# A change to a kernel

A Trainium2 kernel in Tile. Each change is traced through the code before it is run; then its result is given, and at the end why.

## The inputs

From the reference program:

~~~python
D_MODEL = 1024
BATCH = 1
SEQ = 256
DEPTH = 2
GRID_W = 64
D_MIX = D_MODEL
GROUP_W = D_MIX // 4
HEAD_DIM = 64
CONV_A_WIDTH = 31
GQA_HEADS = GROUP_W // HEAD_DIM
GQA_KV_HEADS = 2
CHUNK = 128
SGU_GROUPS = GROUP_W // HEAD_DIM
SGU_GROUP_DIM = GROUP_W // SGU_GROUPS
MLA_HEADS = GROUP_W // HEAD_DIM
MLA_Q_LORA = 3 * D_MODEL // 16
MLA_KV_LORA = D_MODEL // 8
MLA_NOPE = 64
MLA_ROPE = 32
MLA_V = GROUP_W // MLA_HEADS
Q_BLOCK = 128
ROPE_THETA = 10000.0
D_FF = 2816
FFN_CONV_WIDTH = 3
DEEPNORM_ALPHA = (2 * DEPTH) ** 0.25
DEEPNORM_BETA = (8 * DEPTH) ** -0.25
LN_EPS = 1e-5
RMS_EPS = 1e-6
SPLIT_SIZES = (2 * GROUP_W,
               GQA_HEADS * HEAD_DIM,
               GQA_KV_HEADS * HEAD_DIM,
               GQA_KV_HEADS * HEAD_DIM,
               2 * GROUP_W,
               MLA_Q_LORA,
               MLA_KV_LORA,
               MLA_ROPE)
D_IN_PROJ = sum(SPLIT_SIZES)
FFN_RESIDUAL = 0.5
SSD_HEADS = 16
SSD_HEAD_DIM = 64
SSD_GROUPS = 2
BLOCK = 128
def setup_inputs(seed=0):
    out = dict(first_inputs(seed))
    for name, value in second_inputs(seed + 1).items():
        if name != "x":
            out[name + "_2"] = value
    return out
def setup_inputs(seed=0):
    import zlib
    import numpy as np
    out = dict(_drawn_inputs(seed))
    spreads = {}
    factors = {'conv_a_b': 6.826,
     'ln_a_g': 8.0,
     'ln_a_b': 8.0,
     'qk_norm_q': 8.0,
     'qk_norm_k': 8.0,
     'sgu_ln_g': 8.0,
     'sgu_ln_b': 8.0,
     'sgu_b': 8.0,
     'mla_q_norm': 8.0,
     'mla_kv_norm': 8.0,
     'ffn_conv_b': 5.047,
     'mem_norm_2': 7.318,
     'mem_knorm_2': 8.0,
     'ssd_conv_b_2': 3.876,
     'attn_bqkv_2': 4.558,
     'attn_qnorm_2': 7.924,
     'attn_knorm_2': 8.0,
     'attn_sinks_2': 117.503,
     'attn_bo_2': 4.145,
     'xattn_norm_2': 8.0,
     'xattn_qnorm_2': 8.0}
    for name, (base, spread) in spreads.items():
        noise = np.random.default_rng([zlib.crc32(name.encode()), seed]).standard_normal(out[name].shape)
        drawn = base * np.exp(spread * noise) if base else spread * noise
        out[name] = __import__('jax').numpy.asarray(drawn.astype(out[name].dtype))
    for name, factor in factors.items():
        out[name] = (out[name] * factor).astype(out[name].dtype)
    return out
~~~

## The kernel

This version passes the check below. Parts that the changes do not touch are left out, as marked.

~~~python
import math
from contextlib import ExitStack
import numpy as np
import concourse.bass as bass
import concourse.tile as tile
from concourse import mybir
F32 = mybir.dt.float32
F32R = mybir.dt.float32r
AF = mybir.ActivationFunctionType
ALU = mybir.AluOpType
AX = mybir.AxisListType
PSUM = bass.MemoryType.PSUM
P = 128
T = 256
D = 1024
DFF = 2816
NBLK = DFF // P
ALPHA = 4 ** 0.25
LN_EPS = 1e-5
# ... lines 20 to 26 stand in the diff
SWA = "q2 q0 q3 q4 a0 q1 a2 a1 q5 a3 a4 o0 a6 a7 a5 o2 o3 o4 o5 o7 o6 o1"
XA = "q2 Q2 q0 Q0 t2 q1 Q1 t0 q3 s2 t1 Q3 s0 T2 s1 b2 t3 T0 c2 s3 b0 T1 o4 b1 c0 T3 o6 b3 c1 o0 c3 o1 o2 o3 o5 o7"
LATE_RMS, LATE_LN, LATE_BOTH = (10600, 10600), (12400, 0), (18500, 1)
HIGH = 48
XOFF = (48, 48, 0, 48, 0, 0, 48, 48, 0, 0, 48, 48, 0)
WIN_A, WIN_D, WIN_Q, WIN_SV, WIN_U = 0, 4096, 6912, 11008, 13056
BR1 = dict(g6=(0, 384), gcq=(384, 576), gckv=(576, 704), svg=(704, 960), svb=(960, 1216))
BR1_N = 1216
BR_SSD = dict(dtb=(0, 16), alog=(16, 32), dsk=(32, 48))
BR_SWA = dict(gq=(0, 64), gk=(64, 128), sink=(128, 144))
CK = dict(ident=(0, 128), triu=(128, 256), neg=(256, 384), cb=(384, 512), sb=(512, 640),
          cd=(640, 704), sd=(704, 768), corr=(768, 832))
# ... lines 39 to 47 left out
class Kern:
    def __init__(self, tc, ctx, a, out):
# ... lines 50 to 54 left out
        self.wraw = sb("wraw", 3)
        self.whi = sb("whi", 4)
        self.wlo = sb("wlo", 4)
        self.wk = sb("wk", 2)
        self.ps = ctx.enter_context(tc.tile_pool(name="ps", bufs=2, space=PSUM))
# ... lines 60 to 63 left out
        for t in range(2):
            x = self.cp.tile([P, D], F32, name=f"x{t}")
            nc.sync.dma_start(out=x, in_=a["x"][t * P:(t + 1) * P, :])
            self.x.append(x)
# ... lines 68 to 76 left out
    def c(self, n, lo=0, hi=None):
        s, e = CK[n]
        return self.ck[:, s + lo:(e if hi is None else s + hi)]
    def p1(self, n, i):
        s, e = PP[n]
        return self.pp[:, s + i:s + i + 1]
    def bank(self, tag, shape, bufs=None):
        return self.ps.tile(shape, F32, name=tag, tag=tag, bufs=bufs or {"acc": 4, "up": 2, "tr": 2}[tag])
    def load(self, src, n, cut=CUT):
        nc = self.nc
        k = src.shape[0]
        r = self.wraw.tile([P, 2048], F32, name="wr", tag="wr")[:k, :n]
        nc.sync.dma_start(out=r, in_=src)
        h = self.whi.tile([P, 2048 + 64], F32R, name="wh", tag="wh")[:k, HIGH:HIGH + n]
        l = self.wlo.tile([P, 2048], F32R, name="wl", tag="wl")[:k, :n]
        for c in range(0, n, cut):
            s = slice(c, min(n, c + cut))
# ... lines 94 to 96 left out
    def shifted(self, pool, k, name, bufs=1, by=HIGH):
# ... lines 98 to 105 left out
    def defer(self, key, cols, fn):
        if cols:
            self.pending.append([key, cols, fn])
        else:
            fn()
    def settle(self, key):
        for p in [p for p in self.pending if p[0] == key]:
            self.pending.remove(p)
            with self.tc.issue_after(self.last):
                p[2]()
    def passed(self, cols):
# ... lines 117 to 119 left out
        for p in due:
            self.pending.remove(p)
            with self.tc.issue_after(self.last):
                self.fence = p[2](), 30
    def product(self, *args, **kw):
        if self.fence is None:
            m = self.nc.tensor.matmul(*args, **kw)
        else:
            ins, n = self.fence
            self.fence = (ins, n - 1) if n > 1 else None
            with self.tc.issue_after(ins):
                m = self.nc.tensor.matmul(*args, **kw)
        self.last = m.ins
        return m
    def mm3(self, out, sh, sl, mh, ml, first, last):
# ... lines 135 to 137 left out
        mm(out, sl, mh, start=False, stop=last)
        self.passed(3 * math.prod(mh.shape[1:]))
    def mmb(self, out, t, wp, c0, c1, part=range(8)):
        self.settle(("x", t))
        xh, xl = self.xT
        s = slice(t * P, (t + 1) * P)
# ... lines 144 to 164 left out
    def rstd(self, ss, n, scale, eps):
# ... lines 166 to 168 left out
        nc.vector.tensor_scalar(out=v, in0=ss, scalar1=scale, scalar2=eps, op0=ALU.mult, op1=ALU.add)
        nc.gpsimd.tensor_tensor(out=r, in0=v, in1=self.mh[:, 0:1].to_broadcast([P, n]), op=ALU.pow)
        return r
    def gain(self, src, pool=None):
        g = (pool or self.wk).tile([P, D], F32, name="gb", tag="gb", bufs=2)
        self.nc.sync.dma_start(out=g, in_=src.to_broadcast([P, D]))
# ... lines 175 to 191 left out
    def transposes(self, src, n, dst_h, dst_l, w=P, rows=P):
        pt = self.bank("tr", [P, 4, P])
        for k in range(n):
            last = self.nc.tensor.transpose(pt[:w, k, :], src[:, k * w:(k + 1) * w], self.ident)
        self.split(pt[:w, :n, :], dst_h, dst_l)
        return last.ins
    def to_xT(self, src, n, t):
        s = slice(t * P, (t + 1) * P)
        return self.transposes(src, 4, self.xT[0][:, n * 4:n * 4 + 4, s], self.xT[1][:, n * 4:n * 4 + 4, s])
    def norm_ln(self, t, g, b, xT=True, late=(0, 0)):
        nc, x = self.nc, self.x[t]
        m, r = self.ln_stats(x, D)
        for n in range(2):
            s = slice(n * 512, (n + 1) * 512)
            nc.vector.scalar_tensor_tensor(out=x[:, s], in0=x[:, s], scalar=m, in1=g[:, s], op0=ALU.subtract, op1=ALU.mult)
            nc.vector.scalar_tensor_tensor(out=x[:, s], in0=x[:, s], scalar=r, in1=b[:, s], op0=ALU.mult, op1=ALU.add)
            if xT:
                self.defer(("x", t), late[t], lambda n=n, s=s: self.to_xT(x[:, s], n, t))
    def norm_rms(self, t, g, src=None, late=LATE_RMS):
# ... lines 211 to 216 left out
        r = self.rstd(ss[:, 2:3], 1, 1.0 / D, RMS_EPS)
        for n in range(2):
            s = slice(n * 512, (n + 1) * 512)
            xn = self.wk.tile([P, 512], F32, name="xn", tag="xn", bufs=2)
            nc.vector.scalar_tensor_tensor(out=xn, in0=x[:, s], scalar=r[:, 0:1], in1=g[:, s], op0=ALU.mult, op1=ALU.mult)
            self.defer(("x", t), late[t], lambda n=n, xn=xn: self.to_xT(xn, n, t))
    def projector(self, wsrc, nk):
        acc = [[self.bank("acc", [P, 512]) for n in range(2)] for t in range(2)]
        w, cnt = {}, [0, 0]
        def piece(j, oh, ol, kb, tiles=(0, 1)):
# ... lines 227 to 229 left out
            for t in tiles:
                s = slice(t * P, (t + 1) * P)
                first, last = cnt[t] == 0, cnt[t] == nk - 1
                cnt[t] += 1
                for n in range(2):
                    c = slice(n * 512, (n + 1) * 512)
                    for k in range(2):
                        self.mm3(acc[t][n], oh[:, kb + k, s], ol[:, kb + k, s], wh[:, k, c], wl[:, k, c],
                                 first and k == 0, last and k == 1)
        return piece, acc
    def project(self, oh, ol, wsrc, order, early, fin):
        piece, acc = self.projector(wsrc, len(order))
        for j in order[:early]:
            piece(j, oh, ol, 2 * j)
        for t in range(2):
            for j in order[early:]:
                piece(j, oh, ol, 2 * j, (t,))
            fin(t, acc[t])
    def residual(self, t, acc, mode):
        nc = self.nc
        for n in range(2):
            x = self.x[t][:, n * 512:(n + 1) * 512]
            if mode == "alpha":
                nc.vector.scalar_tensor_tensor(out=x, in0=x, scalar=ALPHA, in1=acc[n], op0=ALU.mult, op1=ALU.add)
            elif mode == "half":
                nc.vector.scalar_tensor_tensor(out=x, in0=acc[n], scalar=0.5, in1=x, op0=ALU.mult, op1=ALU.add)
            else:
                nc.vector.tensor_tensor(out=x, in0=acc[n], in1=x, op=ALU.add)
    def finisher(self, mode, post, last=False):
        def fin(t, acc):
            self.residual(t, acc, mode)
            if t == 0 and not last:
# ... lines 262 to 264 left out
    def ffn(self, wi, wo, conv, fin, nj=11, tail=3, nf=2, between=None):
        nc, tc = self.nc, self.tc
        with tc.tile_pool(name="ffn", bufs=2) as fp:
            G = {}
# ... lines 269 to 275 left out
            def evac(b, pu):
                j, bb = b // 2, b % 2
                if bb == 0:
                    G[j] = (self.shifted(fp, 2, "gh", tail),
                            fp.tile([P, 2, T], F32R, name="gl", tag="gl", bufs=tail))
                if conv is None:
                    gate, upv = pu[:, 0], pu[:, 1]
                else:
                    y = fp.tile([P, 2, T], F32, name="y", tag="y", bufs=2)
                    for h in range(2):
                        ch = conv * 44 + h * 22 + b
                        w = lambda i: self.p1("fcw", ch * 3 + i)
                        nc.scalar.activation(out=y[:, h], in_=pu[:, h], func=AF.Identity, scale=w(1), bias=self.p1("fcb", ch))
                        nc.vector.scalar_tensor_tensor(out=y[:, h, 1:], in0=pu[:, h, :T - 1], scalar=w(0), in1=y[:, h, 1:], op0=ALU.mult, op1=ALU.add)
                        nc.vector.scalar_tensor_tensor(out=y[:, h, :T - 1], in0=pu[:, h, 1:], scalar=w(2), in1=y[:, h, :T - 1], op0=ALU.mult, op1=ALU.add)
                    gate, upv = y[:, 0], y[:, 1]
                sg = fp.tile([P, T], F32, name="sg", tag="sg", bufs=2)
                nc.scalar.activation(out=sg, in_=gate, func=AF.Silu)
                g = fp.tile([P, T], F32, name="g", tag="g", bufs=2)
                nc.vector.tensor_tensor(out=g, in0=sg, in1=upv, op=ALU.mult)
                self.split(g, G[j][0][:, bb], G[j][1][:, bb])
            def first():
                ws = [self.loadk(wi[:, b * 2048:(b + 1) * 2048], 8, 256) for b in range(nf)]
                us = {}
                pus = [self.bank("acc", [P, 2, T]) for b in range(nf)]
                for t in range(2):
                    for b in range(nf):
                        pt = self.bank("up", [P, 512])
# ... lines 304 to 316 left out
            def up(b):
                w = self.loadk(wi[:, b * 2048:(b + 1) * 2048], 8, 256, 1024 if b > 5 else CUT)
                pu = [self.bank(tag, [P, 2, T]) for tag in ("up", "tr")]
# ... lines 320 to 323 left out
            acc = [[self.bank("acc", [P, 512]) for n in range(2)] for t in range(2)]
# ... lines 325 to 327 left out
            def down(j, t):
                gh, gl = G[j]
                wh, wl = WD[j]
                s = slice(t * P, (t + 1) * P)
                for n in range(2):
                    c = slice(n * 512, (n + 1) * 512)
                    for k in range(2):
                        self.mm3(acc[t][n], gh[:, k, s], gl[:, k, s], wh[:, k, c], wl[:, k, c], j == 0 and k == 0, j == nj - 1 and k == 1)
            for j in range(1, nj):
                for b in (2 * j, 2 * j + 1):
                    if b >= nf:
                        up(b)
# ... lines 340 to 345 left out
            for t in range(2):
                for j in range(nj - tail, nj):
                    down(j, t)
                fin(t, acc[t])
    def softmax(self, sp, sc, nh, w, scale, ri):
        nc = self.nc
        st = sp.tile([P, 4, 2], F32, name="sm", tag="sm", bufs=4)
        nc.vector.reduce_max(out=st[:, 0, :nh], in_=sc[:, :nh, :w], axis=AX.X)
        nc.vector.tensor_scalar(out=st[:, 1, :nh], in0=st[:, 0, :nh], scalar1=-scale, scalar2=None, op0=ALU.mult)
        pr = sp.tile([P, 2, T], F32, name="pr", tag="w2", bufs=6)
        for h in range(nh):
            nc.scalar.activation(out=pr[:, h, :w], in_=sc[:, h, :w], func=AF.Exp, scale=scale, bias=st[:, 1, h:h + 1], accum_out=st[:, 2, h:h + 1])
        nc.vector.reciprocal(out=ri, in_=st[:, 2, :nh])
        return pr
    def rope(self, sp, src, nh, q, C, S, out):
# ... lines 361 to 368 left out
        t5 = bc(S).rearrange("p n (a b q) -> p n a b q", a=2, b=2)
# ... lines 370 to 372 left out
    def mixer1(self, l, fin):
# ... lines 374 to 376 left out
        with tc.tile_pool(name="mx", bufs=1) as sp:
# ... lines 378 to 380 left out
            sgw = sp.tile([P, 4, P], F32, name="sgw", tag="sgw")
            nc.scalar.dma_start(out=sgw, in_=a["sgu_w"][l])
            sgb = sp.tile([P, 2, P], F32, name="sgb", tag="sgb")
            for h in range(2):
                nc.scalar.dma_start(out=sgb[h * 64:(h + 1) * 64], in_=a["sgu_b"][l, h:h + 1].to_broadcast([64, 2, P]))
            oh = self.shifted(sp, 8, "oh")
            ol = sp.tile([P, 8, T], F32R, name="ol", tag="ol")
            aT = sp.tile([P, 2, T + 30], F32, name="aT", tag="aT")
# ... lines 389 to 400 stand in the diff
                nc.scalar.copy(aT[:, :, 15 + t * P:15 + (t + 1) * P], pt[:, :2, :])
            ca = sp.tile([P, 2, T], F32, name="ca", tag="w2", bufs=6)
            taps = [(b, k) for k in range(31) for b in range(2)]
            def conv(n):
                for b, k in taps[:n]:
                    w = self.p1("caw", (l * 2 + b) * 31 + k)
                    if k == 0:
                        nc.vector.tensor_scalar(out=ca[:, b], in0=aT[:, b, 0:T], scalar1=w, scalar2=self.p1("cab", l * 2 + b), op0=ALU.mult, op1=ALU.add)
                    else:
                        nc.vector.scalar_tensor_tensor(out=ca[:, b], in0=aT[:, b, k:k + T], scalar=w, in1=ca[:, b], op0=ALU.mult, op1=ALU.add)
# ... lines 411 to 417 stand in the diff
                    for b in range(2):
                        tr(pt[:, b, :], ca[:, b, ts_], self.ident)
                    pv = pt[:, :2, :].rearrange("p a b -> p (a b)")
# ... lines 421 to 426 stand in the diff
                    for b in range(2):
                        nc.scalar.activation(out=oa[:, b, ts_], in_=pt2[:, b, :], func=AF.Silu, scale=self.p1("lag", l * 2 + b), bias=self.p1("lab", l * 2 + b))
                    self.split(oa[:, :, ts_], oh[:, 0:2, ts_], ol[:, 0:2, ts_])
            qTd = sp.tile([96, 4, T], F32, name="qTd", tag="qTd")
            kTd = sp.tile([96, 4, T], F32, name="kTd", tag="kTd")
            vd = [sp.tile([P, 4, 64], F32, name=f"vd{t}", tag=f"vd{t}") for t in range(2)]
            wl = {}
            def latent(t):
                if t == 0:
                    wl["D"] = [self.loadk(win[:, WIN_D + i * 1408:WIN_D + (i + 1) * 1408], 4, 352) for i in range(2)]
                pd = self.bank("acc", [P, 512])
                self.mmb(pd[:, :352], t, wl["D"], 0, 352)
                self.settle(("x", 1))
                ss = sp.tile([P, 2], F32, name="ssd", tag="ssd", bufs=2)
                jk = sp.tile([P, 384], F32, name="jk1", tag="w15", bufs=6)
                nc.scalar.activation(out=jk[:, :192], in_=pd[:, :192], func=AF.Square, scale=192 ** -0.5, accum_out=ss[:, 0:1])
                nc.scalar.activation(out=jk[:, 192:320], in_=pd[:, 192:320], func=AF.Square, scale=128 ** -0.5, accum_out=ss[:, 1:2])
                r = self.rstd(ss, 2, 1.0, RMS_EPS)
                cn = sp.tile([P, 320], F32, name="cn", tag="w15", bufs=6)
                nc.vector.scalar_tensor_tensor(out=cn[:, :192], in0=pd[:, :192], scalar=r[:, 0:1], in1=bro("gcq"), op0=ALU.mult, op1=ALU.mult)
                nc.vector.scalar_tensor_tensor(out=cn[:, 192:], in0=pd[:, 192:320], scalar=r[:, 1:2], in1=bro("gckv"), op0=ALU.mult, op1=ALU.mult)
# ... lines 448 to 465 stand in the diff
                self.mm3(pk, ch[:, 2, :], cl[:, 2, :], *wl["ukv"], True, True)
                qf = sp.tile([P, 4, 96], F32, name="qf", tag="w15", bufs=6)
                kf = sp.tile([P, 4, 96], F32, name="kf", tag="w15", bufs=6)
                q3 = pq[:, :384].rearrange("p (n w) -> p n w", n=4)
                k3 = pk.rearrange("p (n w) -> p n w", n=4)
                nc.scalar.copy(qf[:, :, :64], q3[:, :, :64])
                self.rope(sp, q3[:, :, 64:], 4, 8, cd, sd, qf[:, :, 64:])
# ... lines 473 to 478 stand in the diff
                        tr(pt[:96, h, :], f[:, h, :], self.ident)
                    nc.scalar.copy(dst[:, :, t * P:(t + 1) * P], pt[:96])
            qkT = sp.tile([P, 3, T], F32, name="qkT", tag="qkT")
            vb = [sp.tile([P, P], F32, name=f"vb{t}", tag=f"vb{t}") for t in range(2)]
            def grouped(t):
                if t == 0:
                    wl["Q"] = [self.loadk(win[:, WIN_Q + i * 2048:WIN_Q + (i + 1) * 2048], 4, 512) for i in range(2)]
                pq = self.bank("acc", [P, 512])
                self.mmb(pq, t, wl["Q"], 0, 512)
                jk = sp.tile([P, 384], F32, name="jk1", tag="w15", bufs=6)
                nc.scalar.activation(out=jk, in_=pq[:, :384], func=AF.Square)
                ss = sp.tile([P, 6], F32, name="ssq", tag="ssq", bufs=2)
                nc.vector.reduce_sum(out=ss, in_=jk.rearrange("p (n w) -> p n w", n=6), axis=AX.X)
                r = self.rstd(ss, 6, 1.0 / 64, RMS_EPS)
                xn = sp.tile([P, 6, 64], F32, name="xq", tag="w15", bufs=6)
                nc.vector.tensor_tensor(out=xn, in0=pq[:, :384].rearrange("p (n w) -> p n w", n=6), in1=bro("g6").rearrange("p (n w) -> p n w", n=6), op=ALU.mult)
                nc.scalar.copy(vb[t], pq[:, 384:])
# ... lines 496 to 535 stand in the diff
                    wl["S"] = self.loadk(win[:, WIN_SV:WIN_SV + 2048], 8, 256)
                pv = self.bank("acc", [P, 512])
                self.mmb(pv[:, :256], t, [wl["S"]], 0, 256)
                sv = sp.tile([P, 256], F32, name=f"sv{t}", tag="w1", bufs=6)
                nc.scalar.activation(out=sv, in_=pv[:, :256], func=AF.Gelu_apprx_tanh)
                m, r = self.ln_stats(sv, 256)
                nc.vector.scalar_tensor_tensor(out=sv, in0=sv, scalar=m, in1=bro("svg"), op0=ALU.subtract, op1=ALU.mult)
                nc.vector.scalar_tensor_tensor(out=sv, in0=sv, scalar=r, in1=bro("svb"), op0=ALU.mult, op1=ALU.add)
                svn[t] = sv
            uT = sp.tile([P, 2, T], F32, name="uT", tag="w2", bufs=6)
            def gated_u():
                wU = self.loadk(win[:, WIN_U:WIN_U + 2048], 8, 256)
                pu = self.bank("up", [P, 2, T])
                for b in range(2):
                    self.mma(pu[:, b], [wU], b * P)
                nc.scalar.activation(out=uT, in_=pu, func=AF.Gelu_apprx_tanh)
            def spatial():
                pc = self.bank("up", [P, 2, T])
                oc = sp.tile([P, 2, T], F32, name="oc", tag="w2", bufs=6)
                for t in range(2):
                    ts_ = slice(t * P, (t + 1) * P)
                    for g in range(4):
                        nc.tensor.matmul(pc[(g % 2) * 64:(g % 2) * 64 + 64, g // 2, ts_], svn[t][:, g * 64:(g + 1) * 64], sgw[:, g, :], start=True, stop=True)
# ... lines 559 to 574 stand in the diff
                fin(t, proj[1][t])
    def memory(self):
        nc, tc, a = self.nc, self.tc, self.a
        self.memk = self.dr.tile([P, 8, T], F32, name="memk")
        self.memv = self.dr.tile([P, 2, D], F32, name="memv")
        with tc.tile_pool(name="mem", bufs=1) as sp:
            g = self.gain(a["mem_norm_2"])
            gk = sp.tile([P, T], F32, name="gk")
            nc.sync.dma_start(out=gk, in_=a["mem_knorm_2"].to_broadcast([P, T]))
            self.new_xT()
            for t in range(2):
                m = sp.tile([P, D], F32, name=f"m{t}")
                nc.sync.dma_start(out=m, in_=a["mem"][t * P:(t + 1) * P, :])
                self.norm_rms(t, g, src=m, late=(0, 0))
            for n in range(4):
                w = [self.loadk(a["mem_wkv"][:, n * 4096 + i * 2048:n * 4096 + (i + 1) * 2048], 4, 512) for i in range(2)]
                for t in range(2):
                    pm = self.bank("acc", [P, 512])
                    self.mmb(pm, t, w, 0, 512)
                    v = sp.tile([P, 512], F32, name="mv", tag="mv", bufs=3)
                    if n < 2:
                        ss = sp.tile([P, 2], F32, name="ms", tag="ms", bufs=2)
                        for h in range(2):
                            nc.scalar.activation(out=v[:, h * T:(h + 1) * T], in_=pm[:, h * T:(h + 1) * T], func=AF.Square, scale=1.0 / 16, accum_out=ss[:, h:h + 1])
# ... lines 599 to 604 left out
                        kt = sp.tile([P, 4, P], F32, name="kt", tag="kt", bufs=2)
                        nc.scalar.copy(kt, pt)
                        nc.scalar.dma_start(out=self.memk[:, n * 4:n * 4 + 4, t * P:(t + 1) * P], in_=kt)
# ... lines 608 to 610 left out
    def xattn(self, i_, fin):
        nc, tc, a = self.nc, self.tc, self.a
        with tc.tile_pool(name="xa", bufs=1) as sp:
# ... lines 614 to 617 left out
            oh = self.shifted(sp, 8, "oh")
            ol = sp.tile([P, 8, T], F32R, name="ol")
            wq = a["xattn_wq"][i_]
            w = {}
            def query_a(i):
# ... lines 623 to 625 left out
                held["p", i] = self.bank("acc", [P, 512])
                self.mmb(held["p", i], t, w[n], 0, 512, range(4))
            def query(i):
                t, n = i % 2, i // 2
                pq = held.pop(("p", i))
                self.mmb(pq, t, w[n], 0, 512, range(4, 8))
                ss = sp.tile([P, 2], F32, name="xs", tag="xs", bufs=2)
                qn = sp.tile([P, 512], F32, name="qn", tag="qn", bufs=2)
                for h in range(2):
                    nc.scalar.activation(out=qn[:, h * T:(h + 1) * T], in_=pq[:, h * T:(h + 1) * T], func=AF.Square, scale=1.0 / 16, accum_out=ss[:, h:h + 1])
                r = self.rstd(ss, 2, 1.0, RMS_EPS)
                for h in range(2):
                    nc.vector.scalar_tensor_tensor(out=qn[:, h * T:(h + 1) * T], in0=pq[:, h * T:(h + 1) * T], scalar=r[:, h:h + 1], in1=gq, op0=ALU.mult, op1=ALU.mult)
                held["q", i] = qn
            def query_t(i):
                t, n = i % 2, i // 2
                ts_ = slice(t * P, (t + 1) * P)
                self.transposes(held.pop(("q", i)), 4, qh[:, n * 4:n * 4 + 4, ts_], ql[:, n * 4:n * 4 + 4, ts_])
            kv, held = [], {}
            def scores(i):
                t, n = i % 2, i // 2
                if not kv:
                    kv.append(self.loadk(self.memk.rearrange("p a b -> p (a b)"), 8, T))
                    kv.append(self.loadk(self.memv.rearrange("p a b -> p (a b)"), 2, D))
                mk = kv[0]
                ts_ = slice(t * P, (t + 1) * P)
                sc = self.bank("up", [P, 2, T])
                for h in range(2):
                    for k in range(2):
                        b = n * 4 + h * 2 + k
                        self.mm3(sc[:, h], qh[:, b, ts_], ql[:, b, ts_], mk[0][:, b, :], mk[1][:, b, :], k == 0, k == 1)
                rr = sp.tile([P, 2], F32, name="ri", tag="ri", bufs=4)
                held["s", i] = self.softmax(sp, sc, 2, T, 1.0 / 16, rr), rr
            def weights_t(i):
                pr, rr = held.pop(("s", i))
                ph = sp.tile([P, 4, P], F32R, name="ph", tag="ph", bufs=2)
                pl = sp.tile([P, 4, P], F32R, name="pl", tag="pl", bufs=2)
                self.transposes(pr.rearrange("p a b -> p (a b)"), 4, ph, pl)
                held["w", i] = ph, pl, rr
            def values(i):
                n = i // 2
                mv = kv[1]
                ph, pl, rr = held.pop(("w", i))
                po = self.bank("acc", [P, 2, T])
                for h in range(2):
                    c = slice((2 * n + h) * T, (2 * n + h + 1) * T)
                    for k in range(2):
                        self.mm3(po[:, h], ph[:, h * 2 + k, :], pl[:, h * 2 + k, :], mv[0][:, k, c], mv[1][:, k, c], k == 0, k == 1)
                ot = sp.tile([P, 2, T], F32, name="ot", tag="ot", bufs=2)
                nc.vector.tensor_tensor(out=ot, in0=po, in1=rr.unsqueeze(2).to_broadcast([P, 2, T]), op=ALU.mult)
                held["o", i] = ot
            def values_t(i):
                t, n = i % 2, i // 2
                ts_ = slice(t * P, (t + 1) * P)
                ot = held.pop(("o", i))
                self.transposes(ot.rearrange("p a b -> p (a b)"), 4, oh[:, n * 4:n * 4 + 4, ts_], ol[:, n * 4:n * 4 + 4, ts_])
            proj, cnt = [], [0, 0]
            def out(i):
                if not proj:
                    proj.extend(self.projector(a["xattn_wo"][i_], 4))
                proj[0](i // 2, oh, ol, i // 2 * 2, (i % 2,))
                cnt[i % 2] += 1
                if cnt[i % 2] == 4:
                    fin(i % 2, proj[1][i % 2])
            fn = dict(q=query_a, Q=query, t=query_t, s=scores, T=weights_t, b=values, c=values_t, o=out)
            for step in XA.split():
                fn[step[0]](int(step[1:]))
    def ssd(self, fin):
# ... lines 694 to 699 left out
        with tc.tile_pool(name="sd", bufs=1) as sp:
# ... lines 701 to 717 left out
            def gate_z(i):
# ... lines 719 to 722 left out
                pz = self.bank("acc", [P, 512])
# ... lines 724 to 726 left out
            xd, e, q, s2, dt, adt, nac = f("xd"), f("e"), f("q"), f("s2"), f("dt"), f("adt"), f("nac")
# ... lines 728 to 731 left out
            def steps(_):
                pw = self.bank("up", [P, 2, T])
# ... lines 734 to 748 left out
                V.tensor_tensor(out=s2, in0=e, in1=e, op=ALU.mult)
                V.tensor_scalar(out=q, in0=s2, scalar1=1.0 / 19, scalar2=None, op0=ALU.mult)
                for k in (17, 15, 13, 11, 9, 7, 5, 3):
                    V.scalar_tensor_tensor(out=q, in0=q, scalar=1.0 / k, in1=s2, op0=ALU.add, op1=ALU.mult)
# ... lines 753 to 756 left out
                pa = self.bank("up", [P, 2, P])
# ... lines 758 to 766 left out
            def conv(pu, ch, out):
                y = sp.tile([P, T], F32, name="cy", tag="cy", bufs=2)
                w = lambda k: self.p1("scw", ch * 4 + k)
                nc.scalar.activation(out=y, in_=pu, func=AF.Identity, scale=w(3), bias=self.p1("scb", ch))
# ... lines 771 to 773 left out
            def xbc(i, out):
                w = self.loadk(win[:, XBC + i * 2048:XBC + (i + 1) * 2048], 8, 256)
                pu = self.bank("up", [P, 2, T])
                for b in range(2):
                    self.mma(pu[:, b], [w], b * P)
                for b in range(2):
                    conv(pu[:, b], 2 * i + b, out[:, b])
            CT = sp.tile([P, 2, T], F32, name="CT")
# ... lines 782 to 784 left out
            def bmat(_):
# ... lines 786 to 791 left out
                for g in range(2):
                    for c in range(2):
                        s = slice(c * P, (c + 1) * P)
# ... lines 795 to 797 left out
            def xpart(i):
# ... lines 799 to 806 left out
                s = slice((i % 2) * 256, (i % 2 + 1) * 256)
                nc.scalar.copy(xs[i // 2][:, :, s], pt.rearrange("p t b n -> p t (b n)"))
            def decays(g):
                Es = []
                dte = sp.tile([P, 8], F32, name="dte", tag="dte", bufs=2)
                for q4 in range(2):
                    E = k4("E").rearrange("p a (b c) -> p (a b) c", b=2).rearrange("p j (c l) -> p j c l", c=2)
                    for jp in range(2):
# ... lines 815 to 822 left out
                        for jj in range(2):
                            j = g * 8 + q4 * 4 + jp * 2 + jj
                            for c in range(2):
                                nc.scalar.activation(out=E[:, jp * 2 + jj, c, :], in_=pa[:, jj, c, :], func=AF.Exp, bias=nac[:, c, j:j + 1])
                    nc.vector.tensor_copy(dte[:, q4 * 4:q4 * 4 + 4].unsqueeze(2), E[:, :, 0, P - 1:P])
                    for c in range(2):
                        nc.vector.tensor_tensor(out=E[:, :, c, :], in0=E[:, :, c, :], in1=cb[:, g, c, :].unsqueeze(1).to_broadcast([P, 4, P]), op=ALU.mult)
                    Es.append(E)
                dec[g] = Es, dte
            def core(g):
                Es, dte = dec.pop(g)
                gs = slice(g * 512, (g + 1) * 512)
# ... lines 835 to 851 left out
                for t in range(2):
                    py = self.bank("up", [P, 512])
# ... lines 854 to 863 left out
                    s = slice(t * P, (t + 1) * P)
                    self.transposes(y, 4, yh[:, :, s], yl[:, :, s])
                ys[g] = yh, yl
            U = [sp.tile([P, 2, T + 16], F32, name=f"U{i}") for i in range(3)]
            for i in range(3):
                nc.gpsimd.memset(U[i][:, :, 0:16], 0.0)
            def pool(g):
                w = self.loadk(win[:, POOL + g * 2048:POOL + (g + 1) * 2048], 8, 256)
                pu = self.bank("up", [P, 2, T])
                for b in range(2):
                    self.mma(pu[:, b], [w], b * P)
                nc.scalar.copy(U[0][:, :, 16:], pu)
                src = U[0]
                for lv in range(g + 1):
                    d = 1 << lv
                    dst = U[1 + lv % 2]
# ... lines 880 to 885 left out
                nc.vector.scalar_tensor_tensor(out=pm, in0=src[:, :, 16:], scalar=1.0 / (2 << g), in1=U[0][:, :, 16:], op0=ALU.mult, op1=ALU.subtract)
# ... lines 887 to 889 left out
            def pool_out(g):
                mh, ml = pooled.pop(g)
                pw = [v.rearrange("p (k n) -> p k n", k=2) for v in self.load(a["pool_w"][:, g * 512:(g + 1) * 512], 512)]
                po = self.bank("up", [P, 2, T])
                for b in range(2):
                    for k in range(2):
                        c = slice(b * P, (b + 1) * P)
                        self.mm3(po[:, b], pw[0][:, k, c], pw[1][:, k, c], mh[:, k], ml[:, k], k == 0, k == 1)
                ph, pl = r2("ph"), r2("pl")
                for b in range(2):
                    sc = self.p1("psc", 2 * g + b)
                    nc.scalar.activation(out=ph[:, b, :], in_=po[:, b], func=AF.Identity, scale=sc)
                    nc.vector.scalar_tensor_tensor(out=pl[:, b, :], in0=po[:, b], scalar=sc, in1=ph[:, b, :].bitcast(F32), op0=ALU.mult, op1=ALU.subtract)
                yp[g] = ph, pl
            proj = []
            def out(i, tiles=(0, 1)):
                if not proj:
                    proj.extend(self.projector(wout, 8))
                if i < 4:
                    proj[0](i, *ys[i // 2], 2 * (i % 2), tiles)
                else:
                    proj[0](i, *yp[i - 4], 0, tiles)
            dec, ys, yp, pooled = {}, {}, {}, {}
            fn = dict(z=gate_z, t=steps, C=lambda _: xbc(5, CT), B=bmat, x=xpart, e=decays, y=core, p=pool, w=pool_out, o=out)
# ... lines 914 to 920 left out
    def swa(self, fin):
        nc, tc, a = self.nc, self.tc, self.a
        tr = nc.tensor.transpose
        with tc.tile_pool(name="sw", bufs=1) as sp:
# ... lines 925 to 936 left out
            oh = self.shifted(sp, 8, "oh")
            ol = sp.tile([P, 8, T], F32R, name="ol")
            wl = {}
            def qkv(i):
                gi, t = i // 2, i % 2
                c0 = (1024, 0, 512)[gi]
                ts_ = slice(t * P, (t + 1) * P)
                if t == 0:
                    wl[gi] = [self.loadk(a["attn_wqkv"][:, gi * 4096 + k * 2048:gi * 4096 + (k + 1) * 2048], 4, 512) for k in range(2)]
                pq = self.bank("acc", [P, 512])
# ... lines 947 to 952 left out
                x3 = x[:, :nh * 64].rearrange("p (n w) -> p n w", n=nh)
# ... lines 954 to 969 left out
            acc = {}
            def attend(i):
                qt, b, ip = i // 4, i // 2 % 2, i % 2
                qs = slice(qt * P, (qt + 1) * P)
                w = P * (qt + 1)
                if ip == 0:
                    acc[qt, b] = self.bank("up", [P, 8, 64]), sp.tile([P, 4, 8], F32, name="st", tag="st", bufs=2)
                po, st = acc[qt, b]
                scs = [self.bank("acc", [P, 2, T]) for u in range(2)]
                for m in range(2):
                    for u in range(2):
                        k = b * 4 + ip * 2 + m
                        hs = slice(u * 64, (u + 1) * 64)
                        nc.tensor.matmul(scs[u][:, m, :w], qT[hs, k, qs], kT[hs, b, :w], start=True, stop=True)
                for u in range(2):
                    S = sp.tile([P, 2, T], F32, name="S", tag="S", bufs=3)
                    sl = [(ip * 2 + m) * 2 + u for m in range(2)]
                    for m in range(2):
                        h = heads[b * 8 + sl[m]]
                        nc.vector.tensor_tensor_reduce(out=S[:, m, :w], in0=scs[u][:, m, :w], in1=ali[:, h, T - w:], scale=1.0, scalar=sink[:, h:h + 1], op0=ALU.add, op1=ALU.max, accum_out=st[:, 0, sl[m]:sl[m] + 1])
                    for m in range(2):
                        k = sl[m]
                        h = heads[b * 8 + k]
                        nc.vector.tensor_scalar(out=st[:, 1, k:k + 1], in0=st[:, 0, k:k + 1], scalar1=-1.0, scalar2=None, op0=ALU.mult)
                        nc.scalar.activation(out=S[:, m, :w], in_=S[:, m, :w], func=AF.Exp, bias=st[:, 1, k:k + 1], accum_out=st[:, 2, k:k + 1])
                        nc.scalar.activation(out=st[:, 3, k:k + 1], in_=sink[:, h:h + 1], func=AF.Exp, bias=st[:, 1, k:k + 1])
                    pt = self.bank("tr", [P, 2, 2, P])
                    for m in range(2):
                        for kt in range(qt + 1):
                            tr(pt[:, m, kt, :], S[:, m, kt * P:(kt + 1) * P], self.ident)
                    pT = sp.tile([P, 2, 2, P], F32, name="pT", tag="pT", bufs=2)
                    nc.scalar.copy(pT[:, :, :qt + 1, :], pt[:, :, :qt + 1, :])
                    kv = 2 * b + u
                    for m in range(2):
                        for kt in range(qt + 1):
                            nc.tensor.matmul(po[:, sl[m], :], pT[:, m, kt, :], v[kt][:, kv * 64:(kv + 1) * 64], start=kt == 0, stop=kt == qt)
                if ip == 1:
                    last[0] = nc.vector.tensor_tensor(out=st[:, 2], in0=st[:, 2], in1=st[:, 3], op=ALU.add)
                    nc.vector.reciprocal(out=st[:, 2], in_=st[:, 2])
                    ot = sp.tile([P, 8, 64], F32, name="ot", tag="ot", bufs=2)
                    nc.vector.tensor_tensor(out=ot, in0=po, in1=st[:, 2].unsqueeze(2).to_broadcast([P, 8, 64]), op=ALU.mult)
                    self.transposes(ot.rearrange("p n w -> p (n w)"), 4, oh[:, b * 4:b * 4 + 4, qs], ol[:, b * 4:b * 4 + 4, qs])
            proj = []
            def out(i):
                if not proj:
                    proj.extend(self.projector(a["attn_wo"], 4))
                    with tc.issue_after(last[0].ins):
                        for t in range(2):
                            nc.vector.tensor_tensor(out=self.x[t], in0=self.x[t], in1=bo, op=ALU.add)
                proj[0](i // 2, oh, ol, i // 2 * 2, (i % 2,))
                cnt[i % 2] += 1
                if cnt[i % 2] == 4:
                    fin(i % 2, proj[1][i % 2])
            cnt, last = [0, 0], [None]
            fn = dict(q=qkv, a=attend, o=out)
# ... lines 1025 to 1178 left out
~~~

## The check

Each version is built for the chip and then run in the instruction-level simulator with its race detector on. The run must end, and the outputs must be finite and agree with the reference within bounds. A version can fail by a data race, a semaphore race, a deadlock, NaN or inf, wrong values, a read of memory that it has not written, or a refusal by the build. The simulator fills memory that was never written with NaN and refuses most reads of bytes that still belong to an earlier tile. Tile gives a tile its slot at its first write; tiles of one tag take their slots in the order in which the code first writes them, while other ready work may be reordered; a deadlock over slots is found when the kernel is built. The race detector takes semaphore waits and drains, with what follows from them, as order. Queue order serves between TensorE's matmuls and transposes, except in the row-tile case below; on another engine it does not order a compute instruction's write after an earlier compute instruction's read, whatever the distance. It also counts as data races, when nothing orders them, two engines on one PSUM bank and 32-partition quadrant, reads included; two matmuls from different row tiles of one tiling mode into one bank and quadrant; and two Pool instructions in which different Q7 cores both read or both write the same 16 partitions, the cores being counted from each operand's start partition. A wait on an engine's compute instruction covers its earlier compute instructions. Most reads of SBUF or PSUM bytes last written under another tensor's name are refused, padding included.

## Change 1, to the kernel above

~~~diff
--- before.py
+++ after.py
@@ -20,7 +20,8 @@
 RMS_EPS = 1e-6
 BIG = float(2.0 ** 100)
 CUT = 512
-MIX1 = "D0 A0 D1 A1 Q0 v16 Q1 U d1 S0 v18 b1 S1 d0 c b0 o3 a v28 o2"
+MIX1 = ("D0 A0 E0 D1 H0 A1 F0 E1 H1 F1 G0 Q0 v8 G1 Q1 v8 R0 s0 U v8 p0 R1 w0 s1 S0 v8 S1 p1 x0 w1 s2 x1 c "
+        "v8 o30 p2 o31 w2 v12 s3 o20 x2 p3 w3 a x3 o21 n")
 MIX1_OUT = (1, 0)
 SSD = "z0 t z1 C p0 z2 x0 B x2 x1 p1 e0 x3 w0 w1 y0 z3 o4 o5 e1 p2 p3 o0 o1 w3 y1 w2 o7"
 SSD_OUT = (6, 2, 3)
@@ -389,12 +390,16 @@
             nc.gpsimd.memset(aT[:, :, 0:15], 0.0)
             nc.gpsimd.memset(aT[:, :, T + 15:], 0.0)
             wA = [self.loadk(win[:, WIN_A + i * 2048:WIN_A + (i + 1) * 2048], 4, 512) for i in range(2)]
+            held = {}
             def gated(t):
                 pa = self.bank("acc", [P, 512])
                 self.mmb(pa, t, wA, 0, 512)
                 sg = sp.tile([P, 256], F32, name="sig", tag="w1", bufs=6)
                 nc.scalar.activation(out=sg, in_=pa[:, 256:], func=AF.Sigmoid)
                 nc.vector.tensor_tensor(out=sg, in0=pa[:, :256], in1=sg, op=ALU.mult)
+                held["A", t] = sg
+            def gated_t(t):
+                sg = held.pop(("A", t))
                 pt = self.bank("tr", [P, 4, P])
                 for b in range(2):
                     tr(pt[:, b, :], sg[:, b * P:(b + 1) * P], self.ident)
@@ -411,7 +416,6 @@
                 del taps[:n]
             def conv_norm():
                 conv(len(taps))
-                oa = sp.tile([P, 2, T], F32, name="oa", tag="w2", bufs=6)
                 for t in range(2):
                     ts_ = slice(t * P, (t + 1) * P)
                     pt = self.bank("tr", [P, 4, P])
@@ -421,6 +425,12 @@
                     m, r = self.ln_stats(pv, 256)
                     xa = sp.tile([P, 256], F32, name="xa", tag="w1", bufs=6)
                     nc.vector.tensor_scalar(out=xa, in0=pv, scalar1=m, scalar2=r, op0=ALU.subtract, op1=ALU.mult)
+                    held["xa", t] = xa
+            def conv_out():
+                oa = sp.tile([P, 2, T], F32, name="oa", tag="w2", bufs=6)
+                for t in range(2):
+                    ts_ = slice(t * P, (t + 1) * P)
+                    xa = held.pop(("xa", t))
                     pt2 = self.bank("tr", [P, 4, P])
                     for b in range(2):
                         tr(pt2[:, b, :], xa[:, b * P:(b + 1) * P], self.ident)
@@ -448,18 +458,25 @@
                 cd, sd = self.c("cd", t * 32, t * 32 + 32), self.c("sd", t * 32, t * 32 + 32)
                 kr = sp.tile([P, 1, 32], F32, name="kr", tag="kr", bufs=2)
                 self.rope(sp, pd[:, 320:352].unsqueeze(1), 1, 8, cd, sd, kr)
+                held["D", t] = cn, kr
+            def latent_t(t):
+                cn, kr = held.pop(("D", t))
                 pt = self.bank("tr", [P, 4, P])
                 for k in range(2):
                     tr(pt[:96, k, :], cn[:, k * 96:(k + 1) * 96], self.ident)
                 tr(pt[:, 2, :], cn[:, 192:], self.ident)
                 ch = sp.tile([P, 3, P], F32R, name="ch", tag="ch", bufs=1)
                 cl = sp.tile([P, 3, P], F32R, name="cl", tag="cl", bufs=1)
+                held["E", t] = ch, cl, kr
                 self.split(pt[:96, 0:2, :], ch[:96, 0:2, :], cl[:96, 0:2, :])
                 self.split(pt[:, 2, :], ch[:, 2, :], cl[:, 2, :])
+            def latent_up(t):
+                ch, cl, kr = held.pop(("E", t))
+                cd, sd = self.c("cd", t * 32, t * 32 + 32), self.c("sd", t * 32, t * 32 + 32)
                 if t == 0:
                     wl["uq"] = self.loadk(a["w_uq"][l], 2, 384)
                     wl["ukv"] = self.load(a["w_ukv"][l], 512)
-                pq = self.bank("up", [P, 512])
+                pq = self.bank("acc", [P, 512])
                 for k in range(2):
                     self.mm3(pq[:, :384], ch[:96, k, :], cl[:96, k, :], wl["uq"][0][:, k, :], wl["uq"][1][:, k, :], k == 0, k == 1)
                 pk = self.bank("up", [P, 512])
@@ -473,6 +490,9 @@
                 nc.scalar.copy(kf[:, :, :64], k3[:, :, :64])
                 nc.gpsimd.tensor_copy(kf[:, :, 64:], kr.to_broadcast([P, 4, 32]))
                 nc.scalar.copy(vd[t], k3[:, :, 64:])
+                held["F", t] = qf, kf
+            def latent_out(t):
+                qf, kf = held.pop(("F", t))
                 for f, dst in ((qf, qTd), (kf, kTd)):
                     pt = self.bank("tr", [P, 4, P])
                     for h in range(4):
@@ -496,40 +516,53 @@
                 nc.vector.tensor_tensor(out=xn, in0=xn, in1=r.unsqueeze(2).to_broadcast([P, 6, 64]), op=ALU.mult)
                 qk = sp.tile([P, 6, 64], F32, name="qk", tag="w15", bufs=6)
                 self.rope(sp, xn, 6, 16, self.c("cb", t * 64, t * 64 + 64), self.c("sb", t * 64, t * 64 + 64), qk)
+                held["Q", t] = qk
+            def grouped_t(t):
+                qk = held.pop(("Q", t))
                 pt = self.bank("tr", [P, 4, P])
                 q2 = qk.rearrange("p n w -> p (n w)")
                 for k in range(3):
                     tr(pt[:, k, :], q2[:, k * P:(k + 1) * P], self.ident)
                 nc.scalar.copy(qkT[:, :, t * P:(t + 1) * P], pt[:, :3, :])
-            def attend(scores, vget, scale, kb, qt):
-                qs = slice(qt * P, (qt + 1) * P)
-                po = self.bank("up", [P, 512])
+            def operands(i, u, m, qs):
+                if i < 2:
+                    return qTd[:, 2 * u + m, qs], kTd[:, 2 * u + m, :]
+                return qkT[u * 64:(u + 1) * 64, m, qs], qkT[u * 64:(u + 1) * 64, 2, :]
+            def scores(i):
+                qs = slice(i % 2 * P, (i % 2 + 1) * P)
                 ri = sp.tile([P, 4], F32, name="ri", tag="ri", bufs=2)
                 scs = [self.bank("acc", [P, 2, T]) for u in range(2)]
                 for m in range(2):
                     for u in range(2):
-                        lh, rh = scores(u, m, qs)
-                        nc.tensor.matmul(scs[u][:, m, :], lh, rh, start=True, stop=True)
-                for u in range(2):
-                    pr = self.softmax(sp, scs[u], 2, T, scale, ri[:, 2 * u:2 * u + 2])
+                        nc.tensor.matmul(scs[u][:, m, :], *operands(i, u, m, qs), start=True, stop=True)
+                held["s", i] = [self.softmax(sp, scs[u], 2, T, (96 if i < 2 else 64) ** -0.5, ri[:, 2 * u:2 * u + 2]) for u in range(2)], ri
+            def weights_t(i):
+                prs, ri = held.pop(("s", i))
+                pTs = []
+                for pr in prs:
                     pt = self.bank("tr", [P, 4, P])
                     for m in range(2):
                         for kt in range(2):
                             tr(pt[:, m * 2 + kt, :], pr[:, m, kt * P:(kt + 1) * P], self.ident)
                     pT = sp.tile([P, 4, P], F32, name="pT", tag="w2", bufs=6)
                     nc.scalar.copy(pT, pt)
+                    pTs.append(pT)
+                held["p", i] = pTs, ri
+            def values(i):
+                pTs, ri = held.pop(("p", i))
+                po = self.bank("up", [P, 512])
+                for u in range(2):
                     for m in range(2):
                         for kt in range(2):
-                            nc.tensor.matmul(po[:, (2 * u + m) * 64:(2 * u + m + 1) * 64], pT[:, m * 2 + kt, :], vget(u, m, kt), start=kt == 0, stop=kt == 1)
+                            v = vd[kt][:, 2 * u + m, :] if i < 2 else vb[kt][:, u * 64:(u + 1) * 64]
+                            nc.tensor.matmul(po[:, (2 * u + m) * 64:(2 * u + m + 1) * 64], pTs[u][:, m * 2 + kt, :], v, start=kt == 0, stop=kt == 1)
                 ot = sp.tile([P, 4, 64], F32, name="ot", tag="w1", bufs=6)
                 nc.vector.tensor_tensor(out=ot, in0=po[:, :256].rearrange("p (n w) -> p n w", n=4), in1=ri.unsqueeze(2).to_broadcast([P, 4, 64]), op=ALU.mult)
-                self.transposes(ot.rearrange("p n w -> p (n w)"), 2, oh[:, kb:kb + 2, qs], ol[:, kb:kb + 2, qs])
-            def att_d(qt):
-                attend(lambda u, m, qs: (qTd[:, 2 * u + m, qs], kTd[:, 2 * u + m, :]),
-                       lambda u, m, kt: vd[kt][:, 2 * u + m, :], 96 ** -0.5, 6, qt)
-            def att_b(qt):
-                attend(lambda u, m, qs: (qkT[u * 64:(u + 1) * 64, m, qs], qkT[u * 64:(u + 1) * 64, 2, :]),
-                       lambda u, m, kt: vb[kt][:, u * 64:(u + 1) * 64], 64 ** -0.5, 2, qt)
+                held["w", i] = ot
+            def values_t(i):
+                qs = slice(i % 2 * P, (i % 2 + 1) * P)
+                kb = 6 if i < 2 else 2
+                self.transposes(held.pop(("w", i)).rearrange("p n w -> p (n w)"), 2, oh[:, kb:kb + 2, qs], ol[:, kb:kb + 2, qs])
             svn = {}
             def gate(t):
                 if t == 0:
@@ -559,16 +592,22 @@
                     nc.vector.tensor_tensor(out=oc[:, :, ts_], in0=pc[:, :, ts_], in1=sgb, op=ALU.add)
                 nc.vector.tensor_tensor(out=oc, in0=oc, in1=uT, op=ALU.mult)
                 self.split(oc, oh[:, 4:6, :], ol[:, 4:6, :])
-            fn = dict(A=gated, v=conv, a=lambda _: conv_norm(), D=latent, Q=grouped, d=att_d, b=att_b, S=gate,
-                      U=lambda _: gated_u(), c=lambda _: spatial())
             proj = []
             def out(j, tiles=(0, 1)):
                 if not proj:
                     proj.extend(self.projector(wout, 4))
                 proj[0](j, oh, ol, 2 * j, tiles)
-            fn["o"] = out
+            fn = dict(A=gated, v=conv, D=latent, F=latent_up, Q=grouped, s=scores, w=values, S=gate,
+                      U=lambda _: gated_u(), c=lambda _: spatial(), o=lambda i: out(i // 10, (i % 10,)))
+            late = dict(H=gated_t, a=lambda _: conv_norm(), n=lambda _: conv_out(), E=latent_t, G=latent_out, R=grouped_t,
+                        p=weights_t, x=values_t)
             for step in MIX1.split():
-                fn[step[0]](int(step[1:] or 0))
+                k, i = step[0], int(step[1:] or 0)
+                if k in fn:
+                    fn[k](i)
+                else:
+                    with tc.issue_after(self.last):
+                        late[k](i)
             for t in range(2):
                 for j in MIX1_OUT:
                     out(j, (t,))
~~~

### Trace

1. The diff, hunk by hunk.
 - `MIX1` becomes a longer order with new letters (E, H, F, G, R, s, p, w, x, n) and two-digit `o` steps.
 - `gated` splits into `gated`/`gated_t`; `sg` (tag `w1`) is held.
 - `conv_norm` splits; `xa` (`w1`) is held, and `oa` (`w2`) moves to `conv_out`.
 - `latent` splits four ways; `cn`, `kr`, `ch`, `cl`, `qf`, `kf` are held, and `pq` moves from tag `up` to `acc`.
 - `grouped` splits; `qk` (`w15`) is held.
 - `attend` becomes `scores`, `weights_t`, `values`, `values_t`; `scs` (2 x `acc`), `pr` and `pT` (`w2`), `ot` (`w1`), `po` (`up`).
 - The dispatcher maps `o` to `out(i // 10, (i % 10,))` and wraps the transposing steps in `issue_after(self.last)`.

2. Names and first use. `held` is made before `gated`. Every `pop` needs an earlier put: D0 before E0, E0 before F0, F0 before G0, A0 before H0; the same for index 1; Q0 before R0, Q1 before R1. For i = 0 to 3 the order s, p, w, x holds in the string. `a` comes before `n`. `self.last` is set by the products of D0's `mmb` before the first late step, E0. This closes.

3. Do the single-slot `ch` and `cl` close a cycle? Order: E0 writes, F0 reads, E1 writes, F1 reads. F0 stands before E1 in "A1 F0 E1 H1 F1", so the slot is free in time. `kr` has two slots and two tiles. `ri` has two slots: s0 to w0, s1 to w1, s2 to w2, s3 to w3. At s2 the first is done, and at s3 so are s0 and s1. Closed.

4. Tag `w15`, six slots. Printed live tiles: after F1, `qf0 kf0 qf1 kf1` = 4. At Q0, G0 has run: `qf1 kf1`, `jk1`, then `xn`, `qk` = 5 at most. At Q1: G1 has run, `qk0`, `jk1`, `xn`, `qk1` = 4. The temporaries of `rope` stand on lines left out; nothing is decided from them.

5. Tag `w1`, six slots. Order of first writes: `sg0`, `sg1`, `ot0` (w0), `sv0`, `sv1`, `ot1`, `ot2`, `ot3`, `xa0`, `xa1`. At w1 the live ones are `sv0 sv1 ot1`; at `a` they are `ot3 xa0 xa1`. Three of six, closed by the count for the printed tiles.

6. Tag `w2`, six slots. `ca` lives from the first v8 to `a`; `uT` lives from U to c. s0 gives two `pr` (3), U gives 4, p0 adds two `pT` while the `pr` tiles end: at most 6. s1 then p1: `ca uT pr pr pT pT` = 6, with the first `pr` ending before the second `pT`. s2 then c: `ca uT pr pr oc` = 5. p2: `ca pr pr pT pT` = 5. Closed.

7. Do the conv pieces read a complete `aT`? H0 and H1 fill columns 15 to 270 and both precede the first v8; the memsets fill 0 to 14 and 271 on. v takes 8+8+8+8+8+12 = 52 of 62 taps and `a` takes the other 10. Closed.

8. PSUM tags `up` (2) and `tr` (2). `po` of `values(i)` is written and read within w_i. F's `pk`, U's `pu` and c's `pc` are likewise local. Each `tr` tile is evacuated in the step that writes it.

9. Tag `acc`, four slots: `bufs or {"acc": 4, "up": 2, "tr": 2}[tag]`, which with `up` and `tr` is all 8 banks of a partition. First trips: D0 `pd`, A0 `pa`, D1, A1, F0 `pq`, F1 `pq`, Q0 `pq`, Q1 `pq`, each read in its step. s0 takes 2, read by `softmax` at once; the same for s1 and s2. S0 and S1 take one each. Up to `c` all four can come free.

10. Then o30: `proj.extend(self.projector(wout, 4))` makes `acc = [[self.bank("acc", [P, 512]) for n in range(2)] for t in range(2)]`, four tiles. `out(3, (0,))` writes `acc[0][0]` and `acc[0][1]`, two slots taken. o31 is `out(3, (1,))` and writes `acc[1][0]` and `acc[1][1]`; four slots are taken. `cnt` is now [1, 1] of nk = 4. These tiles are accumulators, next written by o20 and o21, then by the `MIX1_OUT` loop, and read last by `fin(t, proj[1][t])` at the end.

11. The string goes on "w2 v12 s3 o20 ...". s3 runs `scs = [self.bank("acc", [P, 2, T]) for u in range(2)]` and its first matmuls write both. That is a fifth and a sixth live tile of a four-slot tag. Can the first write be moved ahead of o30? No: tiles of one tag are first written in code order, so the projector's four come first.

12. Can any accumulator be released before s3 by reordering other ready work? For t = 1, `fin(1)` needs `out(1, (1,))`, which reads `oh[:, 2:4, 128:256]`; x3 writes those (`kb = 2`, i % 2 = 1) from w3, p3, s3. That pair waits on s3 itself.

13. For t = 0, `fin(0)` needs chunk 1 at t = 0 (from x2, independent of s3) and chunk 0 from `n`. `n` reads `xa` from `a`, whose transposes write `tr` tiles. p3's `tr` tiles come earlier in code order than `a`'s, and p3 transposes the `pr` that s3's softmax makes. So `a`'s `tr` tiles are first written only after p3's, hence after s3. `fin(0)` also waits on s3.

14. The cycle is: s3's matmul waits for an `acc` slot; each slot waits for a `fin`; each `fin` waits for s3. The former order put its only `o3` after `b0`, the last attention step, so no `acc` tile followed the projector's.

15. Remaining places. Row halves in `scores`: for i ≥ 2, u = 0 and 1 use different row tiles but separate `scs[u]` banks. `pq` on `acc` stays fp32 in one bank. No engine or memory rule is broken by the moved operands.

16. Weighing: the slot cycle of steps 10 to 14 follows from counts in printed lines and stands on every schedule; it is met while the kernel is built, before any value or race can be seen. The forecast is a deadlock over the `acc` slots at s3.

Verdict before the run: it deadlocks (chance of passing: 3 in 100).

### Result

The version deadlocked.

~~~text
DeadlockException: Deadlock detected!
Tile gb_1721 (needed by I-1722, InstDMACopy from kernel.py::175) is waiting for a slot of tag 'gb' (without tag= or offset=, a tile's tag is its name) of pool 'wk' (bufs=2); all of that tag's slots are held by gb_595, gb_597.
Tile acc_1447 (needed by I-1449, InstMatmult from kernel.py::537) is waiting for a slot of tag 'acc' (without tag= or offset=, a tile's tag is its name) of pool 'ps' (bufs=4); all of that tag's slots are held by acc_1369, acc_1370, acc_1371, acc_1372.
Tile wh_1904 (needed by I-1906, InstTensorCopy from kernel.py::95) is waiting for a slot of tag 'wh' (without tag= or offset=, a tile's tag is its name) of pool 'whi' (bufs=4); all of that tag's slots are held by wh_1591, wh_1615, wh_1730, wh_1742.
Tile wr_2101 (needed by I-2102, InstDMACopy from kernel.py::90) is waiting for a slot of tag 'wr' (without tag= or offset=, a tile's tag is its name) of pool 'wraw' (bufs=3); all of that tag's slots are held by wr_1902, wr_1969, wr_2034.
If the tiles on a line above must be live at the same time, raise bufs= for their tag or give some of them another tag.
  line 1214, in kernel: with tile.TileContext(nc) as tc:
~~~

## Trying a fix

Steps 9 to 14 found this fault: the waiting acc_1447 at kernel.py::537 is the first `scs` tile of `scores(3)`, and acc_1369 to acc_1372 are the four accumulators that `projector` makes at o30. The repair must put s3 before o30.

~~~diff
--- before.py
+++ after.py
@@ -22,5 +22,5 @@
 CUT = 512
 MIX1 = ("D0 A0 E0 D1 H0 A1 F0 E1 H1 F1 G0 Q0 v8 G1 Q1 v8 R0 s0 U v8 p0 R1 w0 s1 S0 v8 S1 p1 x0 w1 s2 x1 c "
-        "v8 o30 p2 o31 w2 v12 s3 o20 x2 p3 w3 a x3 o21 n")
+        "s3 v8 o30 p2 o31 w2 v12 o20 x2 p3 w3 a x3 o21 n")
 MIX1_OUT = (1, 0)
 SSD = "z0 t z1 C p0 z2 x0 B x2 x1 p1 e0 x3 w0 w1 y0 z3 o4 o5 e1 p2 p3 o0 o1 w3 y1 w2 o7"
~~~

With s3 ahead, `scs` is freed by `softmax`, which needs no projector tile, and no later step takes `acc`. The new risk is tag `w2`: at s3 `ca`, two old `pr`, `uT` and `oc` precede the new pair, but `uT` and `oc` end independently. At p2 `ca` and four `pr` leave one slot; the first old `pr` then ends before the second `pT`. `ri` holds two tiles. A fault in the left-out lines remains possible. Chance of passing: 88 in 100.

The patched version passed the check.

The pass confirms that the order with s3 before o30 builds and runs clean; it was not run on a chip. The patch cures the fault for the check and keeps the split steps. The first writes to o31's tiles now wait for the softmax reads of s3. Two wordings are too strong. "The repair must put s3 before o30": a tile takes its slot at its first write, and o30 writes only two of the four accumulators, so by the count of `acc` slots s3 between o30 and o31 would serve too; that order was not run. "no later step takes `acc`": o30 and o31 do.

## Why change 1 failed

The rule that decides is the check's own: tiles of one tag are first written in the order in which the code writes them, so the projector's four tiles cannot step back behind `scs`, and 4 + 2 = 6 live tiles meet four slots. The lines on `gb`, `wh` and `wr` are likely later loads backed up behind the same stop.

On a chip. The build stops while the instructions are being ordered, so no program exists and nothing reaches a chip.

The trace in hindsight. Steps 10 to 14 hold and decided the case: four accumulators live from o31, two more `acc` tiles at s3, and both `fin` calls dependent on s3. Step 4 left the temporaries of `rope` open, since their lines are left out, and step 5 counts printed tiles only. The message lists no `w15`, `w1` or `w2` wait, and the patched version keeps the order of first writes of `w15` and `w1`, so that doubt closes for the build. It does change the order of `w2`: seven tiles are asked for by the end of s3, `ca`, `uT`, `oc` and four `pr`, against six slots. That closes because `uT` and `oc` end without s3, and the pass bears it out.

To carry over. When a projector's first accumulation is moved ahead of other steps, count those of its four long-lived `acc` tiles that are already first written (two for each `t`) against every later step that takes `acc` before `fin`, and follow whether each `fin` depends on that step.
